# A change to a kernel

A Trainium2 kernel in Tile. Each change is traced through the code before it is run; then its result is given, and at the end why.

## The inputs

From the reference program:

~~~python
D_MODEL = 1024
BATCH = 1
SEQ = 1024
DEPTH = 1
PLE_DIM = 256
NORM_EPS = 1e-6
S5_WIDTH = 512
S5_GROUP = 16
S5_GROUPS = S5_WIDTH // S5_GROUP
S5_STATE = 64
S5_DT_MIN = 1e-3
S5_DT_MAX = 1e-1
LRU_WIDTH = 1280
LRU_HEADS = 10
LRU_HEAD_DIM = LRU_WIDTH // LRU_HEADS
LRU_C = 8.0
CONV_WIDTH = 4
IN_SPLITS = (
    S5_WIDTH,
    2 * S5_WIDTH,
    2 * S5_WIDTH + LRU_WIDTH,
    2 * S5_WIDTH + 2 * LRU_WIDTH,
    2 * S5_WIDTH + 2 * LRU_WIDTH + D_MODEL,
)
IN_COLS = 2 * S5_WIDTH + 2 * LRU_WIDTH + 2 * D_MODEL
kernel_name = 'hybrid_s5_rglru_gated_parallel'
~~~

The reference program's inputs, by name, type and shape:

~~~text
x: float32 [1, 1024, 1024]
p: float32 [1, 1, 1024, 256]
g_pre: float32 [1, 1024]
w_in: float32 [1, 1024, 5632]
s5_a_re: float32 [1, 32, 64]
s5_a_im: float32 [1, 32, 64]
s5_log_dt: float32 [1, 32]
s5_b_re: float32 [1, 32, 64, 16]
s5_b_im: float32 [1, 32, 64, 16]
s5_c_re: float32 [1, 32, 16, 64]
s5_c_im: float32 [1, 32, 16, 64]
s5_d: float32 [1, 512]
w_glu: float32 [1, 512, 1024]
w_bs: float32 [1, 512, 1024]
conv_w: float32 [1, 4, 1280]
conv_b: float32 [1, 1280]
lru_w_a: float32 [1, 10, 128, 128]
lru_b_a: float32 [1, 1280]
lru_w_x: float32 [1, 10, 128, 128]
lru_b_x: float32 [1, 1280]
lru_lambda: float32 [1, 1280]
w_bl: float32 [1, 1280, 1024]
w_out: float32 [1, 1024, 1024]
g_post: float32 [1, 1024]
w_ple: float32 [1, 256, 1024]
w_ple_gate: float32 [1, 1024, 1024]
~~~

## The kernel

This version passes the check below. Parts that the changes do not touch are left out, as marked.

~~~python
import math
from contextlib import ExitStack
import concourse.bass as bass
import concourse.tile as tile
from concourse import mybir
from concourse._compat import with_exitstack
from concourse.masks import make_identity
F32 = mybir.dt.float32
F32R = mybir.dt.float32r
I32 = mybir.dt.int32
AF = mybir.ActivationFunctionType
ALU = mybir.AluOpType
PSUM = bass.MemoryType.PSUM
DRAM = bass.MemoryType.DRAM
P = 128
NT = 1024
HT = 512
ND = 8
NS = 4
NL = 10
EPS = 1e-6
MAGIC = 12582912.0
# ... lines 23 to 25 left out
TWO_PI = (6.28125, 0.0019340515136718750, 1.2552365660667419e-06, -4.6957524e-10)
CPAR = (("g_pre", 8), ("g_post", 8), ("lam", 10), ("b_a", 10), ("b_x", 10), ("conv_b", 10), ("conv_w", 40))
SPAR = (("a_re", 16), ("a_im", 16), ("log_dt", 16), ("d_skip", 32),
        ("b_re", 256), ("b_im", 256), ("c_re", 256), ("c_im", 256))
PARTS = ("A11", "S2", "A12", "S3", "S1", "A22", "S4")
# ... lines 31 to 33 left out
    def chunk(names):
        first = len(blocks)
        blocks.extend(names)
        return (first, len(names))
    def cut(c):
        for o in range(0, c[1], 4):
            quads.append(("plain", c, o, min(4, c[1] - o)))
    def col(name, m, ks):
        return [(name, k, m) for k in ks]
    def plain(names):
        for o in range(0, len(names), 8):
            cut(chunk(names[o:o + 8]))
    def pairs(name, rows, nk, gates=None, parts=PARTS):
        h = nk // 2
        lo, hi = range(h), range(h, nk)
        c0 = chunk([b for ks in (lo, hi) for r in rows for b in col(name, r[0], ks)])
        c1 = chunk([b for ks in (lo, hi) for r in rows for b in col(name, r[1], ks)])
        for n, part in enumerate(parts):
            quads.append((part, c0, c1, 4))
            if n == 0 and gates is not None:
                plain([("w_a", gates, 0), ("w_x", gates, 0)])
# ... lines 55 to 80 left out
        for _ in range(2):
# ... lines 82 to 84 left out
BLOCKS, QUADS = weight_plan()
class Weights:
    RING = 6
    RAW = 4
    def __init__(self, ctx, tc, src):
        self.nc = tc.nc
        self.src = src
        self.rawp = ctx.enter_context(tc.tile_pool(name="wraw", bufs=self.RAW))
        self.tmp = ctx.enter_context(tc.tile_pool(name="wtmp", bufs=1))
        self.ring = ctx.enter_context(tc.tile_pool(name="wring", bufs=self.RING))
        self.raws = {}
        self.live = [[], []]
# ... lines 97 to 102 left out
    def load(self, c):
        if c[1] == 2:
            t = self.tmp.tile([P, 2 * P], F32, tag="rawg", name=f"wraw{self.loads}")
        else:
            t = self.rawp.tile([P, 8 * P], F32, tag="raw", name=f"wraw{self.loads}")
        self.loads += 1
        self.nc.sync.dma_start(t[:, :c[1] * P], self.src[:, c[0] * P:(c[0] + c[1]) * P])
        return t
    def fetch(self, upto):
        while self.fetched <= min(upto, len(QUADS) - 1):
            q = QUADS[self.fetched]
            need = 2 if q[0] == "A11" else 1 if q[0] == "plain" and q[2] == 0 else 0
            small = need == 1 and q[1][1] == 2
            live = self.live[small] = [i for i in self.live[small] if i >= len(self.done)]
            if need + len(live) > (1 if small else self.RAW):
                return
            if need:
                last = self.fetched + (6 if need == 2 else 1 if q[1][1] > 4 else 0)
                last += need == 2 and self.fetched + 1 < len(QUADS) and QUADS[self.fetched + 1][0] == "plain"
                live += [last] * need
                self.raws[self.fetched] = [self.load(c) for c in q[1:1 + need]]
            elif q[0] == "plain":
                self.raws[self.fetched] = self.raws[self.fetched - 1]
            self.fetched += 1
    def sum(self, upto):
        G = self.nc.gpsimd
        while len(self.ready) <= min(upto, len(QUADS) - 1):
            i = len(self.ready)
            self.fetch(i)
            q = QUADS[i]
            s = self.sums
            def add(name, a, b, op, into=None):
                if into is None:
                    s[name] = self.tmp.tile([P, HT], F32, tag=name, name=f"w{name}_{i}")
                else:
                    s[name] = s[into]
                G.tensor_tensor(s[name], s[a], s[b], op)
            if q[0] == "plain":
                _, c, o, n = q
                self.ready.append((self.raws[i][0][:, o * P:(o + n) * P], n))
                continue
            if q[0] == "A11":
                r0, r1 = self.raws[i]
                s.update(A11=r0[:, :HT], A12=r0[:, HT:], A21=r1[:, :HT], A22=r1[:, HT:])
            elif q[0] == "S2":
                add("S1", "A21", "A22", ALU.add)
                add("S2", "S1", "A11", ALU.subtract)
            elif q[0] == "S3":
                add("S3", "A11", "A21", ALU.subtract, "A21")
            elif q[0] == "S4":
                add("S4", "A12", "S2", ALU.subtract, "S2")
            self.ready.append((s[q[0]], 4))
    def make(self, upto):
        nc = self.nc
        while len(self.done) <= min(upto, len(QUADS) - 1):
            i = len(self.done)
            self.sum(i)
            src, n = self.ready[i]
            t = self.ring.tile([P, 2, 4, P], F32R, tag="q", name=f"wq{i}")
            hi = t[:, 0].rearrange("p b m -> p (b m)")[:, :n * P]
            lo = t[:, 1].rearrange("p b m -> p (b m)")[:, :n * P]
            nc.scalar.activation(hi, src, AF.Copy)
            nc.gpsimd.tensor_tensor(lo, src, hi.bitcast(F32), ALU.subtract)
            self.done.append(t)
    def next(self):
        self.make(self.pos)
        t = self.done[self.pos]
        n = QUADS[self.pos][3]
        self.pos += 1
        return [(t[:, 0, b, :], t[:, 1, b, :]) for b in range(n)]
    def ahead(self, held=1):
        n = self.pos + self.RING - 1 - held
        self.make(n)
        self.fetch(n + 8)
        self.sum(n + 2)
@with_exitstack
# ... lines 179 to 187 left out
):
    nc = tc.nc
    V, S, G, T = nc.vector, nc.scalar, nc.gpsimd, nc.tensor
    const = ctx.enter_context(tc.tile_pool(name="const", bufs=1))
    dram = ctx.enter_context(tc.tile_pool(name="dram", bufs=1, space=DRAM))
    pp = ctx.enter_context(tc.tile_pool(name="pp", bufs=6, space=PSUM))
    px = ctx.enter_context(tc.tile_pool(name="px", bufs=2, space=PSUM))
    W = Weights(ctx, tc, w)
    pages = ctx.enter_context(tc.tile_pool(name="pages", bufs=1))
    page_pool = {i: pages for i in range(14)}
    def page(i, name, dt=F32R):
        return page_pool[i].tile([P, 2 * NT], dt, tag=f"pg{i}", name=name)
    ple_d = dram.tile([ND, P, NT], F32, name="ple_d")
    sgl_d = dram.tile([ND, P, NT], F32, name="sgl_d")
    sgs_d = dram.tile([ND, P, NT], F32, name="sgs_d")
    sil_d = dram.tile([NS, P, NT], F32, name="sil_d")
    ms_d = dram.tile([ND, P, NT], F32, name="ms_d")
    yl_d = dram.tile([NL, P, NT], F32, name="yl_d")
    u_d = dram.tile([NS, 8, 16, 8, P], F32, name="u_d")
    y_d = dram.tile([NS, 8, 16, 8, P], F32, name="y_d")
    def cst(shape, name, value=None, dt=F32):
        t = const.tile(shape, dt, name=name)
        if value is not None:
            V.memset(t, value)
        return t
# ... lines 213 to 226 left out
    HALF = [slice(0, HT), slice(HT, NT)]
    def split(hi, lo, src, eng=None):
        S.activation(hi, src, AF.Copy)
        (eng or V).tensor_tensor(lo, src, hi.bitcast(F32), ALU.subtract)
    def three(ps, wb, xb, start, stop, more=False):
        (wh, wl), (xh, xl) = wb, xb
        T.matmul(ps, wh, xh, start=start, stop=False, skip_group_check=more)
        T.matmul(ps, wh, xl, start=False, stop=False, skip_group_check=more)
        T.matmul(ps, wl, xh, start=False, stop=stop, skip_group_check=more)
    def bank(name):
        return pp.tile([P, HT], F32, tag="pp", name=name)
    bg = []
    def tick():
        for g in list(bg):
            if next(g, bg) is bg:
                bg.remove(g)
    def drain():
        while bg:
            tick()
    def plain(nk, rhs, name, halves=(0, 1), wblocks=None):
        ps = {h: bank(f"ps_{name}_{h}") for h in halves}
        k = 0
        while k < nk:
            if wblocks is None:
                W.ahead()
            for wb in (wblocks or W.next()):
                for h in halves:
                    three(ps[h], wb, rhs(k, h), k == 0, k == nk - 1)
                k += 1
            if wblocks is None:
                tick()
        return ps
    def two(nk, rhs, name, pre=lambda k: None):
        ps = [[bank(f"ps_{name}{t}_{h}") for h in range(2)] for t in range(2)]
        for k0 in range(0, nk, 4):
            wb = W.next()
            if k0 + 4 <= nk:
                wb += W.next()
            n = len(wb) // 2
            for k in range(k0, k0 + n):
                pre(k)
                if k % 2 == 0:
                    W.ahead(2)
                for t in range(2):
                    for h in range(2):
                        three(ps[t][h], wb[t * n + k - k0], rhs(k, h), k == 0, k == nk - 1)
                tick()
        return ps
    def strassen(ops, kh, npr, pool, name, dest, done, early_12=False, post=lambda: None):
        rng = range(npr)
        def run(op, banks, start):
            W.ahead()
            q = W.next()
            for i in rng:
                for k in range(kh):
                    three(banks[i], q[i * kh + k], ops[op](k), start and k == 0, k == kh - 1, not start)
            tick()
        def banks(n):
            return [bank(f"{name}{n}{i}") for i in rng]
        xs = banks("X")
        run("B11", xs, True)
        u2 = pool if isinstance(pool, list) else [
            pool.tile([P, HT], F32, tag=f"u2{i}", name=f"{name}u2{i}", bufs=2 if npr == 1 else 1) for i in rng]
        for i in rng:
            S.activation(u2[i], xs[i], AF.Copy)
        post()
        ys = banks("Y")
        run("T2", ys, True)
        for i in rng:
            V.tensor_tensor(u2[i], u2[i], ys[i], ALU.add)
        post()
        run("B21", xs, False)
        for i in rng:
            done(i, "11", xs[i])
        post()
        mid = [("T3", banks("Z"), "21", "T4"), ("T1", banks("W"), "12", "B22")]
        if early_12:
            mid.reverse()
        c22 = [dest(i, "22") for i in rng]
        for n, (op, bs, _, _) in enumerate(mid):
            run(op, bs, True)
            for i in rng:
                V.tensor_tensor(c22[i], c22[i] if n else u2[i], bs[i], ALU.add)
                if n:
                    done(i, "22", c22[i])
            post()
        for n, (_, bs, which, op) in enumerate(mid):
            run(op, bs, False)
            for i in rng:
                c = dest(i, which)
                c = u2[i] if n and c is None else c
                V.tensor_tensor(c, u2[i], bs[i], ALU.add)
                done(i, which, c)
            post()
# ... lines 321 to 337 left out
    def tok_rstd(pool, ssq, n, name, res, diag=None):
        nch = n // P
        ps = px.tile([P, HT], F32, tag="px", name=f"pst_{name}")
        for c in range(nch):
            T.matmul(ps[:, c:c + 1], ssq[:, c * P:(c + 1) * P], ones[:, 0:1], start=True, stop=True)
        yield
        v = pool.tile([P, 4, ND], F32, tag="rs", name=f"rs_{name}")
        var, r, t, sd = (v[:, i, :nch] for i in range(4))
        V.tensor_scalar(var, ps[:, :nch], 1.0 / (ND * P), EPS, ALU.mult, ALU.add)
        S.activation(sd, var, AF.Sqrt)
        V.reciprocal(r, sd)
        V.tensor_tensor(t, r, r, ALU.mult)
        V.tensor_tensor(t, t, var, ALU.mult)
        V.tensor_scalar(t, t, -0.5, 1.5, ALU.mult, ALU.add)
        V.tensor_tensor(r, r, t, ALU.mult)
        if diag is None:
            diag = pool.tile([P, nch * P], F32, tag="diag", name=f"diag_{name}")
        diag = diag.rearrange("p (c t) -> p c t", c=nch)
        for h in range(n // HT):
            pb = px.tile([P, HT], F32, tag="px", name=f"psb_{name}_{h}")
            for c in range(4):
                cc = 4 * h + c
                (G if h else V).tensor_scalar(diag[:, cc, :], ident, r[:, cc:cc + 1], None, ALU.mult)
            yield
            for c in range(4):
                cc = 4 * h + c
                T.matmul(pb[:, c * P:(c + 1) * P], ones, diag[:, cc, :], start=True, stop=True)
            res.append(pb)
        yield
    def pexp(take, src, n):
# ... lines 368 to 374 left out
        V.tensor_scalar(si, kf, 126.0, 8388608.0, ALU.add, ALU.mult)
        sc = si.bitcast(F32)
        yield
        V.tensor_scalar(q, x0, 1.0 / math.factorial(9), None, ALU.mult)
        for d in range(8, 0, -1):
            V.scalar_tensor_tensor(q, q, 1.0 / math.factorial(d), x0, ALU.add, ALU.mult)
        yield
        V.scalar_tensor_tensor(e, q, 1.0, sc, ALU.add, ALU.mult)
        V.tensor_scalar(e, e, 2.0, None, ALU.mult)
        V.tensor_tensor(m1, q, sc, ALU.mult)
        V.tensor_scalar(q, sc, 0.5, None, ALU.subtract)
        V.tensor_tensor(m1, m1, q, ALU.add)
        V.tensor_scalar(m1, m1, 2.0, None, ALU.mult)
        return e, m1
    def quarter(t):
        return t.rearrange("p (k n) -> p k n", n=HT)
    tc.swap_default_side()
    s5x = ExitStack()
    sk = s5x.enter_context(tc.tile_pool(name="sk", bufs=1))
    pctx = ExitStack()
    pro = pctx.enter_context(tc.tile_pool(name="pro", bufs=1))
    xt = pro.tile([P, ND, NT], F32, name="xt")
    def two_rows(i, name, dt=F32):
        return page(i, name, dt).rearrange("p (k n) -> p k n", k=2)
    sdp = two_rows(9, "sdp")
    ssq = sdp[:, 0]
    pf, p_hi, p_lo = two_rows(12, "pf"), two_rows(3, "p_hi", F32R), two_rows(6, "p_lo", F32R)
    sqs = two_rows(7, "sqs")
    ple_sb = [two_rows(i, f"ple_sb{i}") for i in (4, 5, 13, 8)]
    scratch = page(2, "scratch", F32)
    NPAR = sum(n for _, n in SPAR)
    pt = scratch[:, :NPAR - 512]
    ET = mybir.EngineType
    ctx.enter_context(tc.manual_schedule(engines={ET.PE, ET.DVE, ET.Activation, ET.Pool}))
    cc = sk.tile([P, 3, 256], F32, name="cc")
    bb = sk.tile([P, 2, 256], F32, name="bb")
    dd = sk.tile([16, 32, 16], F32, name="dd")
    r8 = sk.tile([P, 16], F32, name="r8")
    sinp = sk.tile([P, 128], F32, name="sinp")
    cosp = sk.tile([P, 128], F32, name="cosp")
    pw = sk.tile([P, 2, 9, 16], F32, name="pw")
    toep = sk.tile([P, 4, P], F32, name="toep")
    tq64 = sk.tile([P, 84], F32, name="tq64")
    G.memset(toep, 0.0)
    def load_x(ks):
        for k in ks:
            nc.sync.dma_start(xt[:, k, :], x[k * P:(k + 1) * P, :])
    W.fetch(0)
    for k in range(2):
        for h in range(2):
            nc.sync.dma_start(pf[:, k, HALF[h]], p[k * P:(k + 1) * P, HALF[h]])
    nc.sync.dma_start(cp_t, cpar)
    nc.sync.dma_start(pt, spar[:, :NPAR - 512])
    W.fetch(1)
    load_x(range(0, 3))
    W.fetch(2)
    load_x(range(3, 6))
    W.fetch(3)
    load_x(range(6, 8))
    W.fetch(7)
    nc.sync.dma_start(cc[:, :2], spar[:, NPAR - 512:].rearrange("p (r n) -> p r n", r=2))
    W.make(0)
    for k in range(2):
        for h in range(2):
            split(p_hi[:, k, HALF[h]], p_lo[:, k, HALF[h]], pf[:, k, HALF[h]])
    W.make(1)
    def g16(t):
        return t.rearrange("p (i c) -> p i c", i=16)
    pw_r, pw_i = pw[:, 0], pw[:, 1]
    bb_r, bb_i = g16(bb[:, 0]), g16(bb[:, 1])
    def s5_params():
        used = [NPAR - 512]
        def take(n):
            used[0] += n
            assert used[0] <= 2 * NT
            return scratch[:, used[0] - n:used[0]]
        pv = {}
        o = 0
        for nm, n in SPAR[:-2]:
            pv[nm] = pt[:, o:o + n]
            o += n
        ex_in = take(26)
        V.tensor_copy(ex_in[:, 0:16], pv["log_dt"])
        V.scalar_tensor_tensor(ex_in[:, 16:26], cp["lam"], -1.0, cp["lam"], ALU.mult, ALU.min)
        ex1, _ = yield from pexp(take, ex_in, 26)
        dt = ex1[:, 0:16]
        el = ex1[:, 16:26]
        yield
        z, z2, lg = take(10), take(10), take(10)
        V.tensor_scalar(z, el, 2.0, None, ALU.add)
        V.reciprocal(z, z)
        V.tensor_tensor(z, z, el, ALU.mult)
        V.tensor_tensor(z2, z, z, ALU.mult)
        V.tensor_scalar(lg, z2, 1.0 / 19.0, None, ALU.mult)
# ... lines 469 to 479 left out
        V.tensor_scalar(mg_in[:, 16:32], mg_in[:, 0:16], 8.0, None, ALU.mult)
        ex2, em2 = yield from pexp(take, mg_in, 32)
        mag, em1 = ex2[:, 0:16], em2[:, 0:16]
        V.tensor_copy(r8, ex2[:, 16:32])
# ... lines 484 to 495 left out
        S.activation(sn, ph, AF.Sin, scale=0.5)
        S.activation(cs, ph, AF.Sin, scale=-0.5, bias=halfpi)
# ... lines 498 to 533 left out
        V.tensor_tensor(zr, zr, tz, ALU.add)
        V.tensor_tensor(zr, zr, den, ALU.mult)
        yield
        V.tensor_tensor(zi, ni, lr, ALU.mult)
        V.tensor_tensor(tz, nr, li, ALU.mult)
        V.tensor_tensor(zi, zi, tz, ALU.subtract)
        V.tensor_tensor(zi, zi, den, ALU.mult)
        bt = g16(take(256))
        zrb = zr.unsqueeze(2).to_broadcast([P, 16, 16])
        zib = zi.unsqueeze(2).to_broadcast([P, 16, 16])
        yield
        V.tensor_tensor(bb_r, g16(pv["b_re"]), zrb, ALU.mult)
        V.tensor_tensor(bt, g16(pv["b_im"]), zib, ALU.mult)
        V.tensor_tensor(bb_r, bb_r, bt, ALU.subtract)
        yield
        V.tensor_tensor(bb_i, g16(pv["b_im"]), zrb, ALU.mult)
        V.tensor_tensor(bt, g16(pv["b_re"]), zib, ALU.mult)
        V.tensor_tensor(bb_i, bb_i, bt, ALU.add)
        yield
        V.tensor_scalar(cc[:, 2], cc[:, 1], -1.0, None, ALU.mult)
        V.tensor_tensor(
            dd, ident[:16, :16].unsqueeze(1).to_broadcast([16, 32, 16]),
            pv["d_skip"][:16].unsqueeze(2).to_broadcast([16, 32, 16]), ALU.mult)
    prep = s5_params()
    def prep_steps(n):
        for _ in range(n):
            next(prep, None)
    prep_steps(3)
    def square(k):
        S.activation(sqs[:, k % 2] if k else ssq, xt[:, k, :], AF.Square)
        if k == ND - 1:
            for h in range(2):
                V.tensor_tensor(ssq[:, HALF[h]], ssq[:, HALF[h]], sqs[:, k % 2, HALF[h]], ALU.add)
        elif k:
            V.tensor_tensor(ssq, ssq, sqs[:, k % 2], ALU.add)
        if 0 < k < ND - 1:
            prep_steps(1)
    def ple(m, wb):
        ps = plain(2, lambda k, h: (p_hi[:, k, HALF[h]], p_lo[:, k, HALF[h]]), f"ple{m}", wblocks=wb)
        sb = ple_sb[m // 2][:, m % 2]
        for h in range(2):
            S.activation(sb[:, HALF[h]], ps[h], AF.Copy)
        nc.sync.dma_start(ple_d[m], sb)
    rb = []
    stats = tok_rstd(pro, ssq, NT, "pre", rb, sdp[:, 1])
    after = {0: (0,), 1: (1, 2), 2: (3,), 3: (4, 5), 4: (6,), 5: (7,)}
    for m in range(ND):
        if m % 2 == 0:
            wb = W.next()
        if m == ND - 1:
            next(stats)
        ple(m, wb[2 * (m % 2):2 * (m % 2) + 2])
        for k in after.get(m, ()):
            square(k)
        if m in (1, 4):
            W.make(2 + m // 4)
        if m == ND - 2:
            W.make(5)
    for _ in stats:
        pass
    hq = {n: [quarter(page(i0 + j, f"h{n}{j}")) for j in range(2)]
          for n, i0 in (("B11", 0), ("B21", 4), ("B12", 10), ("B22", 12))}
    def hplain(k, h):
        hi, lo = hq[f"B{1 + k // 4}{1 + h}"]
        return hi[:, k % 4, :], lo[:, k % 4, :]
    def h_hi(k):
        for h in range(2):
            xs = xt[:, k, HALF[h]]
            V.scalar_tensor_tensor(xs, xs, gpre[:, k:k + 1], rb[h], ALU.mult, ALU.mult)
            S.activation(hplain(k, h)[0], xs, AF.Copy)
    def h_build(k):
        if k == 0:
            h_hi(0)
        if k + 1 < ND:
            h_hi(k + 1)
        for h in range(2):
            hi, lo = hplain(k, h)
            (G if h else V).tensor_tensor(lo, xt[:, k, HALF[h]], hi.bitcast(F32), ALU.subtract)
    def u_pair(m, pre):
        ps = two(ND, hplain, f"u{m}", pre)
        for t in range(2):
            for h in range(2):
                up = pro.tile([P, 8, 64], F32, tag=f"up{h}", name=f"up{h}_{m + t}")
                S.activation(up.rearrange("p j k -> p k j"), ps[t][h].rearrange("p (k j) -> p k j", j=8), AF.Copy)
                nc.sync.dma_start(
                    u_d[m + t].rearrange("g c j k -> (g c) j k")[:, :, 64 * h:64 * h + 64], up)
    u_pair(0, h_build)
    def t_build():
        yield
        for n, i0 in (("T2", 2), ("T3", 6), ("T1", 8)):
            hops[n] = [quarter(page(i0 + j, f"h{n}{j}")) for j in range(2)]
        for k in range(4):
            E = G if k == 3 else V
            q11, q12, q21, q22 = (xt[:, 4 * (a // 2) + k, HALF[a % 2]] for a in range(4))
            E.tensor_tensor(q11, q12, q11, ALU.subtract)
            E.tensor_tensor(q12, q22, q12, ALU.subtract)
            E.tensor_tensor(q22, q22, q11, ALU.subtract)
        yield
        for n, a in (("T2", 3), ("T3", 1), ("T1", 0)):
            for k in range(4):
                split(hops[n][0][:, k, :], hops[n][1][:, k, :], xt[:, 4 * (a // 2) + k, HALF[a % 2]],
                      G if k % 2 else V)
                if k % 2:
                    yield
        hops["T4"] = [quarter(page(10 + j, f"hT4{j}")) for j in range(2)]
        for k in range(4):
            q = xt[:, 4 + k, HALF[0]]
            V.tensor_tensor(q, q, xt[:, 4 + k, HALF[1]], ALU.subtract)
            split(hops["T4"][0][:, k, :], hops["T4"][1][:, k, :], q, G if k % 2 else V)
    hops = {n: hq[n] for n in ("B11", "B21", "B22")}
    def t_after_prep():
        for _ in prep:
            next(prep, None)
            next(prep, None)
            yield
        yield from t_build()
    bg.append(t_after_prep())
    u_pair(2, lambda k: None)
    drain()
    hop = {n: (lambda k, t=t: (t[0][:, k, :], t[1][:, k, :])) for n, t in hops.items()}
    pctx.close()
    ev = s5x.enter_context(tc.tile_pool(name="ev", bufs=2))
    wk = s5x.enter_context(tc.tile_pool(name="wk", bufs=1))
    c_re, c_im, c_nim = (g16(cc[:, i]) for i in range(3))
    cosv = cosp.rearrange("p (m i) -> p m i", m=8)
    sinv = sinp.rearrange("p (m i) -> p m i", m=8)
    s5 = {}
    def s5_table(hb):
        i0 = 2 * hb
        tt = wk.tile([P, 2, 2, P], F32, tag="tt", name=f"tt{hb}", bufs=2)
        s5["tt", hb] = tt
        sa = wk.tile([P, 2, 2, 64], F32, tag="sa", name=f"sa{hb}")
        sb = wk.tile([P, 2, 2, 64], F32, tag="sb", name=f"sb{hb}")
        V.memset(tt[:, 0, :, 0:1], 1.0)
        V.memset(tt[:, 1, :, 0:1], 0.0)
        for m in range(7):
            n = 1 << m
            er = cosv[:, m + 1, i0:i0 + 2].unsqueeze(1).unsqueeze(3).to_broadcast([P, 2, 2, n])
            ei = sinv[:, m + 1, i0:i0 + 2].unsqueeze(1).unsqueeze(3).to_broadcast([P, 2, 2, n])
            src = tt[:, :, :, 0:n]
            V.tensor_tensor(sa[:, :, :, :n], src, er, ALU.mult)
            V.tensor_tensor(sb[:, :, :, :n], src, ei, ALU.mult)
            V.tensor_tensor(tt[:, 0, :, n:2 * n], sa[:, 0, :, :n], sb[:, 1, :, :n], ALU.subtract)
            V.tensor_tensor(tt[:, 1, :, n:2 * n], sa[:, 1, :, :n], sb[:, 0, :, :n], ALU.add)
            if m >= 3:
                yield
    def powers(t, hb, sl):
        return t[:, sl, 2 * hb:2 * hb + 2].rearrange("p d i -> p i d").unsqueeze(3)
    def s5_out_weights(hb):
        i0 = 2 * hb
        ca_r, ca_i = (wk.tile([P, 2, 9, 16], F32, tag=f"ca_{n}", name=f"ca_{n}{hb}", bufs=2) for n in "ri")
        s5["ca", hb] = (ca_r, ca_i)
        t9 = wk.tile([P, 4, P], F32, tag="kt", name=f"t9_{hb}").rearrange("p g m -> p (g m)")[:, :288]
        t9 = t9.rearrange("p (i d c) -> p i d c", i=2, d=9)
        pr, pi = (powers(t, hb, slice(0, 9)).to_broadcast([P, 2, 9, 16]) for t in (pw_r, pw_i))
        cr, ci, cn = (t[:, i0:i0 + 2, :].unsqueeze(2).to_broadcast([P, 2, 9, 16]) for t in (c_re, c_im, c_nim))
        G.tensor_tensor(ca_r, pr, cr, ALU.mult)
# ... lines 691 to 695 left out
    def s5_main(hb, table):
        b, i0, g0 = hb // 2, 2 * hb, 4 * (hb % 2)
        ta = wk.tile([P, 2, 2, P], F32, tag="ta", name=f"ta{hb}")
        tb = wk.tile([P, 2, 2, P], F32, tag="tb", name=f"tb{hb}")
        U = wk.tile([P, 4, P], F32, tag="U", name=f"U{hb}")
        for j in range(8):
            nc.sync.dma_start(U[16 * j:16 * j + 16], u_d[b][g0:g0 + 4, :, j, :].rearrange("g c k -> c g k"))
        tt = s5["tt", hb]
        ca_r, ca_i = s5["ca", hb]
        wt = ta.rearrange("p r i (j c) -> p r i j c", j=8)
        wu = tb[:, 0].rearrange("p i (j c) -> p i j c", j=8)
        qr, qi = (powers(t, hb, slice(7, None, -1)).to_broadcast([P, 2, 8, 16]) for t in (pw_r, pw_i))
        br, bi = (t[:, i0:i0 + 2, :].unsqueeze(2).to_broadcast([P, 2, 8, 16]) for t in (bb_r, bb_i))
        V.tensor_tensor(wt[:, 0], qr, br, ALU.mult)
# ... lines 710 to 714 left out
        dec = wk.tile([P, 2, 2, P], F32, tag="dec", name=f"dec{hb}")
# ... lines 716 to 718 left out
        ps = px.tile([P, HT], F32, tag="px", name=f"pwin{hb}")
# ... lines 720 to 723 left out
        win = wk.tile([P, 2, 2, P], F32, tag="win", name=f"win{hb}")
        S.activation(win.rearrange("p r i n -> p (r i n)"), ps, AF.Copy)
        yield
        kt = wk.tile([P, 4, P], F32, tag="kt", name=f"kt{hb}")[:16]
        for g2 in range(2):
            ps = px.tile([P, HT], F32, tag="px", name=f"pkt{hb}_{g2}")
            rows = slice(64 * g2, 64 * g2 + 64)
            for i in range(2):
                for n, (bt_, ct_) in enumerate(((bb_r, ca_r), (bb_i, ca_i))):
                    T.matmul(ps[:16, i * P:(i + 1) * P], bt_[rows, i0 + i, :],
                             ct_[rows, i, 0:8, :].rearrange("p d c -> p (d c)"), start=n == 0, stop=n == 1)
            S.activation(kt[:, g2::2, :], ps[:16, :2 * P].rearrange("p (g m) -> p g m", g=2), AF.Copy)
        V.tensor_tensor(kt[:, :, 0:16], kt[:, :, 0:16], dd[:, 4 * hb:4 * hb + 4, :], ALU.add)
        for j in range(8):
            nc.sync.dma_start(toep[16 * j:16 * j + 16, :, 16 * j:P], kt[:, :, 0:P - 16 * j])
        yield
        pin = px.tile([P, 2, 2, P], F32, tag="px", name=f"pin{hb}")
        for i in range(2):
            for g2 in range(2):
                cols = slice(64 * g2, 64 * g2 + 64)
                for r in range(2):
                    T.matmul(pin[cols, r, i, :], win[:, r, i, cols], U[:, 2 * i + g2, :],
                             start=True, stop=True)
        next(table, None)
        yield
        q = wk.tile([P, 2, 2, P], F32, tag="q", name=f"q{hb}")
# ... lines 750 to 759 left out
        V.tensor_tensor_scan(qf, dec.rearrange("p r i k -> p (r i k)"), qf, 0.0, ALU.mult, ALU.add)
        next(table, None)
        e = P - 1
        V.tensor_tensor(ta, q, cosb, ALU.mult)
# ... lines 764 to 767 left out
        yield
        next(table, None)
        ysb = wk.tile([P, 4, P], F32, tag="kt", name=f"ysb{hb}")
        for g2 in range(2):
            ps = px.tile([P, HT], F32, tag="px", name=f"py{hb}_{g2}")
            rows = slice(64 * g2, 64 * g2 + 64)
            for i in range(2):
                gl = 2 * i + g2
                o_ = ps[:, i * P:(i + 1) * P]
                T.matmul(o_, toep[:, gl, :], U[:, gl, :], start=True, stop=False)
                for r, ct_ in enumerate((ca_r, ca_i)):
                    T.matmul(o_, ct_[rows, i, 1:9, :].rearrange("p d c -> p (d c)"), q[rows, r, i, :],
                             start=False, stop=r == 1)
            S.activation(ysb[:, g2::2, :], ps[:, :2 * P].rearrange("p (g k) -> p g k", g=2), AF.Gelu_apprx_tanh)
        for j in range(8):
            nc.sync.dma_start(y_d[b][g0:g0 + 4, :, j, :].rearrange("g c k -> c g k"), ysb[16 * j:16 * j + 16])
        for _ in table:
            pass
    def s5_all():
        yield from s5_table(0)
        s5_out_weights(0)
        yield
        for hb in range(8):
            table = s5_table(hb + 1) if hb < 7 else iter(())
            yield from s5_main(hb, table)
    def ev_tile(name):
        return ev.tile([P, HT], F32, tag="c", name=name, bufs=4)
    def light(wm, m, dst, silu, pool, tmp):
        def dest(i, which):
            return tmp(f"c{which}_{wm}")
        def done(i, which, c):
            row, h = m + int(which[0]) - 1, int(which[1]) - 1
            t = c
            if which == "11" or silu:
                t = tmp(f"sg{which}_{wm}")
            S.activation(t, c, AF.Sigmoid)
            if silu:
                V.tensor_tensor(t, t, c, ALU.mult)
            nc.sync.dma_start(dst[row][:, HALF[h]], t)
        strassen(hop, 4, 1, pool, f"L{wm}", dest, done)
    bg.append(s5_all())
    for m in range(0, ND, 2):
        light(36 + m, m, sgl_d, False, ev, ev_tile)
    for m in range(0, ND, 2):
        light(28 + m, m, sgs_d, False, ev, ev_tile)
    light(4, 0, sil_d, True, ev, ev_tile)
    drain()
    s5x.close()
    lctx = ExitStack()
    l1 = lctx.enter_context(tc.tile_pool(name="l1", bufs=1))
    def lru_pair(m):
        xp = l1.tile([P, NT + 3], F32, tag="xp", name=f"xp{m}")
        c = l1.tile([P, NT], F32, tag="c", name=f"c{m}", bufs=2)
        g = l1.tile([P, NT], F32, tag="g", name=f"g{m}", bufs=2)
        V.memset(xp[:, 0:3], 0.0)
        w_ = [conv_w[:, 4 * m + j:4 * m + j + 1] for j in range(4)]
        def taps(h, js):
            cs = c[:, HALF[h]]
            for j in js:
                xs = xp[:, h * HT + j:h * HT + j + HT]
                if j == 3:
                    V.tensor_scalar(cs, xs, w_[3], conv_b[:, m:m + 1], ALU.mult, ALU.add)
                else:
                    V.scalar_tensor_tensor(cs, xs, w_[j], cs, ALU.mult, ALU.add)
        def dest(i, which):
            if which == "12":
                return xp[:, 3 + HT:]
            return g[:, HALF[int(which[1]) - 1]]
        def done(i, which, v):
            if which == "11":
                S.activation(xp[:, 3:3 + HT], v, AF.Copy)
                bg.append(lru_rest(m, taps, c, g))
            elif which == "12":
                taps(1, (3, 0, 1, 2))
        strassen(hop, 4, 1, l1, f"R{m}", dest, done, True)
    def lru_rest(m, taps, c, g):
# ... lines 844 to 847 left out
        chl = [l1.tile([P, 2, HT], F32R, tag=f"chl{h}", name=f"chl{m}{h}") for h in range(2)]
        split(chl[0][:, 0], chl[0][:, 1], c[:, HALF[0]])
        yield
        yield
        r = l1.tile([P, NT], F32, tag="r", name=f"r{m}")
        i = l1.tile([P, NT], F32, tag="i", name=f"i{m}")
        wb = W.next()
        def gates(h):
            for t, b, bias in ((r, wb[0], b_a), (i, wb[1], b_x)):
                ps = px.tile([P, HT], F32, tag="px", name=f"pg{m}{h}")
                three(ps, b, (chl[h][:, 0], chl[h][:, 1]), True, True)
                S.activation(t[:, HALF[h]], ps, AF.Sigmoid, bias=bias[:, m:m + 1])
        gates(0)
        split(chl[1][:, 0], chl[1][:, 1], c[:, HALF[1]])
        yield
        ta = l1.tile([P, NT], F32, tag="ta", name=f"lta{m}")
        sq = l1.tile([P, NT], F32, tag="sq", name=f"sq{m}")
        gates(1)
        S.activation(sq, g, AF.Sigmoid)
        yield
        S.activation(ta, r, AF.Tanh, scale=sp8[:, m:m + 1])
        V.tensor_tensor(i, i, c, ALU.mult)
        V.tensor_tensor(g, g, sq, ALU.mult)
        yield
        S.activation(r, r, AF.Exp, scale=nsp8[:, m:m + 1])
        yield
        S.activation(sq, r, AF.Square)
        yield
        V.scalar_tensor_tensor(ta, sq, 1.0, ta, ALU.add, ALU.mult)
        S.activation(ta, ta, AF.Sqrt)
        V.tensor_tensor(i, i, ta, ALU.mult)
        V.tensor_tensor_scan(sq, r, i, 0.0, ALU.mult, ALU.add)
        for _ in range(3 if m < NL - 1 else 1):
            yield
        V.tensor_tensor(g, sq, g, ALU.mult)
        nc.sync.dma_start(yl_d[m], g)
    for m in range(NL):
        lru_pair(m)
    def op_pages(names, idx):
        t = {n: page(i, f"{names}{n}").rearrange("p (s k n) -> p s k n", s=2, k=2)
             for n, i in zip(("B11", "T2", "B21", "T3", "T1", "T4", "B22"), idx)}
        return t, {n: (lambda k, v=v: (v[:, 0, k, :], v[:, 1, k, :])) for n, v in t.items()}
    gops = {}
    gel = []
    def gel_load():
        for i in range(2):
            gel.append(page(i, f"gel{i}", F32).rearrange("p (k j c) -> p k j c", k=2, j=8))
        for b in range(NS):
            nc.sync.dma_start(gel[b // 2][:, b % 2], y_d[b].rearrange("g c j k -> (g c) j k"))
    yl = [None] * NL
    def yl_page(m):
        t = page(2 + m, f"yl{m}", F32).rearrange("p (s n) -> p s n", s=2)
        nc.sync.dma_start(t[:, 1], yl_d[m])
        yl[m] = t.bitcast(F32R)
        return t
    def yl_split(m, t):
        if m in (6, 8):
            S.activation(yl[m][:, 0], t[:, 1], AF.Copy)
        else:
            V.tensor_copy(yl[m][:, 0], t[:, 1])
        (G if m in (2,) else V).tensor_tensor(yl[m][:, 1], t[:, 1], t[:, 0], ALU.subtract)
    def yl_make():
        ts = []
        for pages_, splits in ((0, 0), (2, 0), (4, 0), (6, 1), (8, 2), (9, 3), (10, 4), (10, 7), (10, 8), (10, 10)):
            while len(ts) < pages_:
                ts.append(yl_page(len(ts)))
            if splits == 4:
                gel_load()
            while yl_done[0] < splits:
                yl_split(yl_done[0], ts[yl_done[0]])
                yl_done[0] += 1
            yield
    yl_done = [0]
    ylg = yl_make()
    bg.append(ylg)
    spare = []
    for tag, nb in (("xp", 1), ("c", 2)):
        t = l1.tile([P, NT + 3 if tag == "xp" else NT], F32, tag=tag, name=f"spare_{tag}", bufs=nb)
        spare += [t[:, HALF[0]], t[:, HALF[1]]]
    def spare_tile(name):
        spare.append(spare.pop(0))
        return spare[-1]
    light(6, 2, sil_d, True, l1, spare_tile)
    for gen in [g for g in bg if g is not ylg]:
        for _ in gen:
            pass
        bg.remove(gen)
    lctx.close()
    rp = ctx.enter_context(tc.tile_pool(name="rp", bufs=1))
    page_pool.update({i: rp for i in (14, 15, 16, 17, 18)})
    hctx = ExitStack()
    h2 = hctx.enter_context(tc.tile_pool(name="h2", bufs=1))
    def gel_build():
        while ylg in bg:
            yield
        gt, gop = op_pages("ge", range(12, 19))
        gops.update(gop)
        gq = [gel[a // 2][:, :, :, 64 * (a % 2):64 * (a % 2) + 64].rearrange("p k j c -> p k c j")
              for a in range(4)]
        yield from build_ops(
            gq, {n: [v[:, s].rearrange("p k (c j) -> p k c j", j=8) for s in range(2)] for n, v in gt.items()},
            lambda: V)
    def ylr(k, h):
        return yl[k][:, 0, HALF[h]], yl[k][:, 1, HALF[h]]
    def bl(ds):
        gs = {}
        for d in ds:
            for h in range(2):
                gs[d, h] = h2.tile([P, HT], F32, tag=f"g{d % 2}{h}", name=f"blg{d}{h}")
                nc.sync.dma_start(gs[d, h], sgl_d[d][:, HALF[h]])
        ps = two(NL, ylr, "bl") if len(ds) > 1 else [plain(NL, ylr, f"bl{ds[0]}")]
        for t, d in enumerate(ds):
            for h in range(2):
                V.tensor_tensor(gs[d, h], gs[d, h], ps[t][h], ALU.mult)
                nc.sync.dma_start(ms_d[d][:, HALF[h]], gs[d, h])
    bg.append(gel_build())
    bl((0, 1))
    bl((2,))
    drain()
    ysf = [page(i, f"ysf{i}", F32).rearrange("p (k n) -> p k n", k=2) for i in range(2)]
    for js, kk in (((0, 2), 0), ((1, 3), 1)):
        for i in range(2):
            nc.sync.dma_start(ysf[i][:, kk, :], sil_d[js[i]])
    et = quarter(page(11, "et", F32))
    ec = [h2.tile([P, HT], F32, tag=f"g0{i}", name=f"ec{i}") for i in range(2)]
    def glu(kk):
        def dest(i, which):
            return {"12": None, "22": ec[i], "21": et[:, 2 + i, :]}[which]
        def done(i, which, v):
            y = ysf[i][:, kk, HALF[int(which[1]) - 1]]
            if which[0] == "1":
                t = et[:, 2 + i, :]
                S.activation(t, v, AF.Sigmoid)
                V.tensor_tensor(y, y, t, ALU.mult)
            if which == "21":
                V.tensor_tensor(y, y, v, ALU.mult)
            elif which == "12":
                V.tensor_tensor(y, y, ec[i], ALU.mult)
        strassen(gops, 2, 2, [et[:, i, :] for i in range(2)], f"E{kk}", dest, done)
# ... lines 987 to 989 left out
    def ys_build():
        t = yl_page(NL - 1)
        yield
        yl_split(NL - 1, t)
        for kk in range(2):
            yield from build_ops([ysf[a // 2][:, kk, HALF[a % 2]] for a in range(4)],
                                 {n: [v[:, s, kk, :] for s in range(2)] for n, v in yt.items()}, lambda: V)
    bg.append(ys_build())
    for d in range(3, ND):
        bl((d,))
    drain()
    mpg = ((3, 4, 5, 6), (7, 8, 9, 10))
    def quads8(idx, name):
        t = [[quarter(page(idx[2 * s + q], f"{name}{s}{q}")) for q in range(2)] for s in range(2)]
        return lambda s, k: t[s][k // 4][:, k % 4, :]
    mt = [quads8(mpg[h], f"mg{h}") for h in range(2)]
    gsp = [quarter(page(i, f"gsp{i}", F32)) for i in (0, 11)]
    mlp = quarter(page(1, "mlp", F32))
    ftp = quarter(page(2, "ftp", F32))
    slot = [0, 0]
    todo, late, mls = [], [], []
    def prefetch():
        while len(mls) < min(len(todo), 3):
            _, _, row, h = todo[len(mls)]
            slot[1] += 1
            ml = mlp[:, slot[1] % 4, :]
            nc.sync.dma_start(ml, ms_d[row][:, HALF[h]])
            mls.append(ml)
    def merge(n):
        for _ in range(min(n, len(todo))):
            g, v, row, h = todo.pop(0)
            ml = mls.pop(0)
            prefetch()
            if v is not None:
                V.tensor_tensor(g, g, v, ALU.mult)
            (G if row % 4 == 1 else V).tensor_tensor(g, g, ml, ALU.add)
            S.activation(mt[h](0, row), g, AF.Copy)
            late.append((mt[h](1, row), g, mt[h](0, row).bitcast(F32)))
            if len(late) > 1:
                V.tensor_tensor(*late.pop(0), ALU.subtract)
    for d in range(0, ND, 4):
        def dest(i, which, d=d):
            return None if which == "12" else ftp[:, 2 * int(which[1]) - 2 + i, :]
        def done(i, which, v, d=d):
            row, h = d + 2 * i + int(which[0]) - 1, int(which[1]) - 1
            n = slot[0] = slot[0] + 1
            g = gsp[n // 4 % 2][:, n % 4, :]
            nc.sync.dma_start(g, sgs_d[row][:, HALF[h]])
            if which == "11":
                V.tensor_tensor(g, g, v, ALU.mult)
                v = None
            todo.append((g, v, row, h))
            prefetch()
        u2 = [h2.tile([P, HT], F32, tag=f"g{d // 4}{i}", name=f"Fu{i}{d}") for i in range(2)]
        strassen(yop, 2, 2, u2, f"F{d}", dest, done, post=lambda: merge(1 + len(todo) // 4))
    def merge_rest():
        while todo:
            merge(2)
            yield
        while late:
            V.tensor_tensor(*late.pop(0), ALU.subtract)
        load_x()
    bg.append(merge_rest())
    x1p = []
    def load_x():
        for i in (11, 12, 13, 14):
            x1p.append(page(i, f"x1{i}", F32).rearrange("p (k n) -> p k n", k=2))
        for k in range(ND):
            nc.sync.dma_start(x1p[k // 2][:, k % 2], x[k * P:(k + 1) * P, :])
    def x1(k, h):
        return x1p[k // 2][:, k % 2, HALF[h]]
    plp, sbp, sqp = (quarter(page(i, n, F32)) for i, n in ((0, "plp"), (1, "sbp"), (2, "sqp")))
    def out_half(h):
        mix = [quarter(page(15 + 2 * h + q, f"mix{h}{q}", F32)) for q in range(2)]
        ssq = sqp[:, h, :]
# ... lines 1065 to 1085 left out
    x1hl = {}
    def post_half(h, mix, ssq):
        out_ = []
        yield from tok_rstd(po, ssq, HT, f"post{h}", out_)
        rb = out_[0]
        x1hl[h] = hl = quads8(mpg[h], f"x1hl{h}")
        for k in range(ND):
            mk = mix[k // 4][:, k % 4, :]
            V.tensor_tensor(mk, mk, rb, ALU.mult)
            V.scalar_tensor_tensor(x1(k, h), mk, gpost[:, k:k + 1], x1(k, h), ALU.mult, ALU.add)
            split(hl(0, k), hl(1, k), x1(k, h))
            yield
    def gate_half(h, hl):
        for m in range(ND):
            pl = plp[:, m % 4, :]
            nc.sync.dma_start(pl, ple_d[m][:, HALF[h]])
            ps = plain(ND, lambda k, _: (hl(0, k), hl(1, k)), f"pg{h}{m}", (h,))[h]
            sb = sbp[:, m % 4, :]
            S.activation(sb, ps, AF.Sigmoid)
            V.tensor_tensor(sb, sb, pl, ALU.mult)
            V.tensor_tensor(sb, sb, x1(m, h), ALU.add)
            nc.sync.dma_start(out[m * P:(m + 1) * P, HALF[h]], sb)
# ... lines 1108 to 1110 left out
    po = ctx.enter_context(tc.tile_pool(name="po", bufs=1))
# ... lines 1112 to 1118 left out
def kernel(**inputs):
# ... lines 1120 to 1123 left out
    def cols(v):
        return v.reshape(-1, P).T
# ... lines 1126 to 1131 left out
    def states(v):
        return v.reshape(16, P).T
    def chans(v):
        return v.reshape(16, P, 16).transpose(1, 0, 2).reshape(P, 256)
    v = {
# ... lines 1137 to 1146 left out
        "d_skip": np.tile(a["s5_d"][0].reshape(32, 16).T, (8, 1)),
# ... lines 1148 to 1161 left out
    aps = [
        nc.dram_tensor(n, t.shape, mybir.dt.from_np(t.dtype), kind="ExternalInput").ap()
        for n, t in arrays.items()
    ]
    aps.append(nc.dram_tensor("out_t", (NT, NT), F32, kind="ExternalOutput").ap())
# ... lines 1167 to 1171 left out
~~~

## The check

Each version is built for the chip and then run in the instruction-level simulator with its race detector on. The run must end, and the outputs must be finite and agree with the reference within bounds. A version can fail by a data race, a semaphore race, a deadlock, NaN or inf, wrong values, a read of memory that it has not written, or a refusal by the build. The simulator fills memory that was never written with NaN and refuses most reads of bytes that still belong to an earlier tile. Tile gives a tile its slot at its first write; tiles of one tag take their slots in the order in which the code first writes them, while other ready work may be reordered; a deadlock over slots is found when the kernel is built.

## Change 1, to the kernel above

~~~diff
--- before.py
+++ after.py
@@ -399,7 +399,7 @@
     sdp = two_rows(9, "sdp")
     ssq = sdp[:, 0]
     pf, p_hi, p_lo = two_rows(12, "pf"), two_rows(3, "p_hi", F32R), two_rows(6, "p_lo", F32R)
-    sqs = two_rows(7, "sqs")
+    sqs = [two_rows(i, f"sqs{i}") for i in (0, 1)]
     ple_sb = [two_rows(i, f"ple_sb{i}") for i in (4, 5, 13, 8)]
     scratch = page(2, "scratch", F32)
     NPAR = sum(n for _, n in SPAR)
@@ -431,13 +431,13 @@
     load_x(range(3, 6))
     W.fetch(3)
     load_x(range(6, 8))
-    W.fetch(7)
     nc.sync.dma_start(cc[:, :2], spar[:, NPAR - 512:].rearrange("p (r n) -> p r n", r=2))
     W.make(0)
     for k in range(2):
         for h in range(2):
             split(p_hi[:, k, HALF[h]], p_lo[:, k, HALF[h]], pf[:, k, HALF[h]])
     W.make(1)
+    W.fetch(7)
     def g16(t):
         return t.rearrange("p (i c) -> p i c", i=16)
     pw_r, pw_i = pw[:, 0], pw[:, 1]
@@ -558,16 +558,14 @@
     def prep_steps(n):
         for _ in range(n):
             next(prep, None)
-    prep_steps(3)
+    prep_steps(5)
     def square(k):
-        S.activation(sqs[:, k % 2] if k else ssq, xt[:, k, :], AF.Square)
-        if k == ND - 1:
-            for h in range(2):
-                V.tensor_tensor(ssq[:, HALF[h]], ssq[:, HALF[h]], sqs[:, k % 2, HALF[h]], ALU.add)
-        elif k:
-            V.tensor_tensor(ssq, ssq, sqs[:, k % 2], ALU.add)
-        if 0 < k < ND - 1:
-            prep_steps(1)
+        sq = sqs[k % 2][:, k // 2 % 2] if k else ssq
+        S.activation(sq, xt[:, k, :], AF.Square)
+        if k:
+            for h in range(2) if k == ND - 1 else (slice(None),):
+                s = HALF[h] if k == ND - 1 else h
+                V.tensor_tensor(ssq[:, s], ssq[:, s], sq[:, s], ALU.add)
     def ple(m, wb):
         ps = plain(2, lambda k, h: (p_hi[:, k, HALF[h]], p_lo[:, k, HALF[h]]), f"ple{m}", wblocks=wb)
         sb = ple_sb[m // 2][:, m % 2]
@@ -576,7 +574,7 @@
         nc.sync.dma_start(ple_d[m], sb)
     rb = []
     stats = tok_rstd(pro, ssq, NT, "pre", rb, sdp[:, 1])
-    after = {0: (0,), 1: (1, 2), 2: (3,), 3: (4, 5), 4: (6,), 5: (7,)}
+    after = {0: (0,), 1: (1, 2), 2: (3,), 3: (4,), 4: (5, 6), 5: (7,)}
     for m in range(ND):
         if m % 2 == 0:
             wb = W.next()
@@ -585,9 +583,9 @@
         ple(m, wb[2 * (m % 2):2 * (m % 2) + 2])
         for k in after.get(m, ()):
             square(k)
-        if m in (1, 4):
-            W.make(2 + m // 4)
-        if m == ND - 2:
+        if m in (1, 3):
+            W.make(2 + m // 3)
+        if m == ND - 1:
             W.make(5)
     for _ in stats:
         pass
@@ -606,23 +604,29 @@
             h_hi(0)
         if k + 1 < ND:
             h_hi(k + 1)
+        prep_steps(1)
         for h in range(2):
             hi, lo = hplain(k, h)
             (G if h else V).tensor_tensor(lo, xt[:, k, HALF[h]], hi.bitcast(F32), ALU.subtract)
     def u_pair(m, pre):
+        ups = quarter(page(9 - m // 2, f"up{m}", F32))
         ps = two(ND, hplain, f"u{m}", pre)
         for t in range(2):
             for h in range(2):
-                up = pro.tile([P, 8, 64], F32, tag=f"up{h}", name=f"up{h}_{m + t}")
+                up = ups[:, 2 * t + h].rearrange("p (j k) -> p j k", j=8)
                 S.activation(up.rearrange("p j k -> p k j"), ps[t][h].rearrange("p (k j) -> p k j", j=8), AF.Copy)
                 nc.sync.dma_start(
                     u_d[m + t].rearrange("g c j k -> (g c) j k")[:, :, 64 * h:64 * h + 64], up)
     u_pair(0, h_build)
     def t_build():
-        yield
+        for _ in range(3):
+            prep_steps(3)
+            yield
+        for _ in prep:
+            pass
         for n, i0 in (("T2", 2), ("T3", 6), ("T1", 8)):
             hops[n] = [quarter(page(i0 + j, f"h{n}{j}")) for j in range(2)]
-        for k in range(4):
+        for k in (3, 0, 1, 2):
             E = G if k == 3 else V
             q11, q12, q21, q22 = (xt[:, 4 * (a // 2) + k, HALF[a % 2]] for a in range(4))
             E.tensor_tensor(q11, q12, q11, ALU.subtract)
@@ -633,21 +637,14 @@
             for k in range(4):
                 split(hops[n][0][:, k, :], hops[n][1][:, k, :], xt[:, 4 * (a // 2) + k, HALF[a % 2]],
                       G if k % 2 else V)
-                if k % 2:
-                    yield
+            yield
         hops["T4"] = [quarter(page(10 + j, f"hT4{j}")) for j in range(2)]
         for k in range(4):
             q = xt[:, 4 + k, HALF[0]]
             V.tensor_tensor(q, q, xt[:, 4 + k, HALF[1]], ALU.subtract)
             split(hops["T4"][0][:, k, :], hops["T4"][1][:, k, :], q, G if k % 2 else V)
     hops = {n: hq[n] for n in ("B11", "B21", "B22")}
-    def t_after_prep():
-        for _ in prep:
-            next(prep, None)
-            next(prep, None)
-            yield
-        yield from t_build()
-    bg.append(t_after_prep())
+    bg.append(t_build())
     u_pair(2, lambda k: None)
     drain()
     hop = {n: (lambda k, t=t: (t[0][:, k, :], t[1][:, k, :])) for n, t in hops.items()}
~~~

### Trace

1. The hunks in order.
- `sqs` moves from one page (tag pg7) to a list of two pages, tags pg0 and pg1.
- `W.fetch(7)` moves from before the `cc` load to after `W.make(1)`; it touches tag raw (4 slots) and the sync queue.
- `prep_steps(3)` becomes `prep_steps(5)`. `square` writes `sqs[k % 2][:, k // 2 % 2]` and takes no prep steps.
- `after` moves square 5 from m=3 to m=4.
- `W.make(3)` moves from m=4 to m=3 and `W.make(5)` from m=6 to m=7; tag q (6 slots).
- `h_build` gains one prep step. `u_pair` takes its staging from `page(9 - m // 2, ...)`, tags pg9 (m=0) and pg8 (m=2), instead of `pro` tags up0 and up1.
- `t_build` drives the prep itself over three yields, computes k=3 first, and yields once per operand. `t_after_prep` goes.

2. `sqs`. By hand: k=1 gives page 1 row 0, k=2 page 0 row 1, k=3 page 1 row 1, k=4 page 0 row 0, k=5 page 1 row 0, k=6 page 0 row 1, k=7 page 1 row 1. Each row is written by `S.activation(sq, xt[:, k, :], AF.Square)` just before its read. The two halves at k=7 use `HALF[h]`; for the other k, `s = h = slice(None)`. The next tiles of pg0 and pg1 are B11 hi and lo, first written by `h_hi(0)` and `h_build(0)`, after the last `square(7)` at m=5. No cycle: the readers of `sqs` sit earlier in V's order. All of k=0..7 are still summed: (0),(1,2),(3),(4),(5,6),(7).

3. Weights. The prologue needs quads 0 to 3, taken by `W.next()` at m=0, 2, 4, 6. `make(0)` and `make(1)` come first, `make(2)` at m=1, `make(3)` at m=3, and `make(5)` at m=7. Ring tiles 0 to 5 fill six slots, so none of these waits on reuse. `fetch` returns when live raws would exceed 4. At the new place `len(self.done)` is 2, so entries with last below 2 are dropped, which only permits more loads. Those loads reuse slots whose readers were already issued in `make`. The block order comes from `weight_plan`, partly left out, but `fetch` governs itself by the same counts. Closed.

4. Prep steps. Does anything read prep results before they exist? `s5_params` is partly left out. Its outputs `r8`, `bb`, `pw`, `dd`, `cosp`, `sinp` are read by `s5_all`, and `sp8`, `nsp8` by `lru_rest`, after `drain()`. Scratch is pg2; its next tile is T2 hi, taken by `page(i0 + j, ...)` after `for _ in prep: pass`. So every prep access is traced before T2's first write. `cc[:, 2]` reads `cc[:, 1]`, loaded by DMA earlier. `next(prep, None)` is harmless once the generator ends.

5. `up` layout. `quarter` turns [P, 2048] into [P, 4, 512]; `ups[:, 2 * t + h]` gives indices 0 to 3, distinct. The rearrangement to [P, 8, 64] fits 512 columns. The DMA reads the whole [P, 8, 64], as before. All are SBUF fp32 written by ScalarE, legal.

6. pg9 for m=0. Tiles of pg9 in first-write order, up to the `drain()` after `u_pair(2)`: `sdp`, `up0`, then T1 lo. The last readers of `sdp` are the matmuls of `tok_rstd`, issued before u_pair(0). `up0` is written after `two` returns and read only by four DMAs. `bg` is empty during u_pair(0), so T1 lo comes later. Closed by `bg.append(t_build())` standing after `u_pair(0, h_build)`.

7. pg8 for m=2. Here `9 - 2 // 2` is 8. Tiles of pg8 up to the `drain()` after `u_pair(2)` are `ple_sb8`, `up2`, and T1 hi from `("T1", 8)`. Question: which of `up2` and T1 hi is first written earlier? `up2` is requested at the top of `u_pair(2)`, but its slot is given at its first write, the `S.activation(up...)` after `two` returns.

8. Ticks inside that `two`: nk is 8 and k0 is 0 then 4. `k0 + 4 <= nk` holds both times, so two quads of 4 blocks give n=4, which is also what covers k=0..7. `tick()` runs once per k, so 8 ticks. `t_build` by tick:
- ticks 1, 2, 3: `prep_steps(3)` and `yield` each;
- tick 4: any rest of prep, the operand pages, the four difference sets, and the `yield` after them;
- tick 5: the T2 splits;
- tick 6: the T3 splits;
- tick 7: the T1 splits, `split(hops[n][0][:, k, :], ...)`, writing T1 hi on pg8 and T1 lo on pg9;
- tick 8: T4, and the end.
T1 hi is therefore first written at tick 7, before `two` returns and before `up2` is first written. Order on pg8: `ple_sb8`, T1 hi, `up2`.

9. pg8 has one slot (`bufs=1`). `up2` can take it only when T1 hi is released, that is after all accesses to T1 hi. Those include the reads by `run(op, ...)` with op "T1" in every `strassen(hop, ...)`: the nine lights, the ten LRU pairs, and `light(6, ...)`. All of them are traced after u_pair(2).

10. Could ScalarE skip `up2`'s copy and go on? `tc.manual_schedule(engines={ET.PE, ET.DVE, ET.Activation, ET.Pool})` keeps the named engines in code order. The Trainium skill's TensorE page also has matmuls start and complete in program order, and its PSUM page calls ScalarE's queue strict FIFO. The first light already needs ScalarE behind the stuck copy: `S.activation(u2[i], xs[i], AF.Copy)` precedes V's add of Y into `u2` and everything that frees further banks. The u banks hold 4 of the 6 pp slots until `up2`'s copies drain them. X and Y take the other two, so Z or W, the banks for T3 and T1, cannot be obtained. So the T1 reads wait on ScalarE, and ScalarE waits on the T1 reads. The cycle is closed.

11. Could the T1 writes instead fall into `drain()`? That needs at least nine ticks; the count gives T1 at tick 7 of 8, with one tick to spare. Tick 4 holds only one yield after the differences. The number of prep steps cannot delay it, since any rest of prep would be run off within tick 4 without a yield.

12. The remaining places. T4 on pg10 and pg11 follows B12, whose last reads are at k=3 with h=1; the T4 writes come at tick 8. T2 on pg2/pg3 follows scratch and `p_hi`; T3 on pg6/pg7 follows `p_lo`, with pg7 now unused before it. T1 hi after `ple_sb8` waits only on prologue DMAs. In `t_build`, k=3 first touches only its own columns of `xt`, and each k is independent. These are sound.

13. Weighing: the one fault found is the pg8 order, T1 hi before `up2`, with T1 hi alive through the lights and the LRU pairs. It follows from code order on fixed-order engines and does not depend on timing. It should be met as a deadlock over slots while the kernel is built, before any value is computed.

Verdict before the run: it deadlocks (chance of passing: 4 in 100).

### Result

The version deadlocked.

~~~text
DeadlockException: Deadlock detected!
Tile wraw33_3313 (needed by I-3314, InstDMACopy from kernel.py::109) is waiting for a slot of tag 'rawg' of pool 'wtmp' (bufs=1); all of that tag's slots are held by wraw30_3142.
Tile wraw12_945 (needed by I-946, InstDMACopy from kernel.py::109) is waiting for a slot of tag 'raw' of pool 'wraw' (bufs=4); all of that tag's slots are held by wraw10_571, wraw11_573, wraw8_456, wraw9_458.
Tile up2_662 (needed by I-866, InstActivation from kernel.py::617) is waiting for a slot of tag 'pg8' of pool 'pages' (bufs=1); all of that tag's slots are held by hT10_760.
Tile U1_1296 (needed by I-1297, InstDMACopy from kernel.py::699) is waiting for a slot of tag 'U' of pool 'wk' (bufs=1); all of that tag's slots are held by U0_1040.
If the tiles on a line above must be live at the same time, raise bufs= for their tag or give some of them another tag.
  line 1164, in kernel: with tile.TileContext(nc) as tc:
~~~

## Trying a fix

Steps 7 to 10 found it: `up2_662` (I-866, line 617) waits for pg8, held by `hT10_760`, which is T1 hi. The single `yield` per operand set it off. The other three lines of the message likely follow. T1 must start only after `two` returns.

~~~diff
--- before.py
+++ after.py
@@ -638,5 +638,6 @@
                 split(hops[n][0][:, k, :], hops[n][1][:, k, :], xt[:, 4 * (a // 2) + k, HALF[a % 2]],
                       G if k % 2 else V)
-            yield
+                if k % 2:
+                    yield
         hops["T4"] = [quarter(page(10 + j, f"hT4{j}")) for j in range(2)]
         for k in range(4):
~~~

Ticks 1 to 4 stay; T2 takes ticks 5 and 6, T3 ticks 7 and 8, so T1 hi is first written in `drain()`, behind the `up2` copies, and waits only for their DMAs. T4 follows the B12 reads. The margin is exactly eight ticks, with none spare; no page or bank is added. The left-out prep lines could hide a second fault, but their steps keep their order, so a pass is likely. Chance of passing: 92 in 100.

The patched version passed the check.

The pass confirms the pg8 order as the fault; the patched version was not run on a chip. The patch cures that order. It gives up the change's one `yield` per operand: T1 and T4 are now built in `drain()` instead of under the matmuls of `u_pair(2)`. The staging on page 8 was the other half of the clash; `pro` tags `up0` and `up1`, as before the change, are another place to mend.

## Why change 1 failed

The deciding rule is that a tile gets its slot at its first write, while every page tag has one slot. It comes from the check's text and from `bufs=1` of the pool `pages`; the message confirms it. Before the change, `up` lay in `pro` under tags of its own, so no background tick could take its slot, wherever the T1 splits fell.

On a chip. The build stops while the instructions are being ordered, so no program exists and nothing reaches a chip.

The trace in hindsight. Steps 7 and 8 decided it, and steps 9 to 11 close the cycle; all of these hold. Step 11 counted one tick to spare before T1 would fall into `drain()`; the patch adds two, one in T2 and one in T3, so T1 starts at tick 9. Step 3 leaned on the partly omitted `weight_plan` and step 4 on the partly omitted `s5_params`. The failed build alone did not settle their doubts, but the patched version keeps those `sqs`, fetch, make and prep edits and passed. The trace named no second fault, and the run showed none.

To carry over. When a staging buffer moves onto a single-slot page shared with a long-lived tile, count the background ticks before its first write, not before its `page()` call, and see which tile claims the slot first and where its last reader stands.
